# Hybrid attention, retention and MLP layer with adaptive normalisation

A Trainium2 kernel in raw Bass, and a series of changes to it. Each change is traced through the code, then its result is given.

Weight tiles arrive from the Sync queue into two slots of `w_raw`; the Scalar engine writes their high part to `w_hi` (`wo_hi` for the second output part) and counts `s_whi`, the Vector engine (GpSimd for tiles 0 and 1) writes the remainder to `w_lo` (`wo_lo`) and counts `s_wlo`, and the Tensor engine multiplies each tile in three passes over the high and low parts of its other operand, such as `act_hi` and `act_lo`. During the 22 projection tiles the last four modulation vectors, the query-key norm and 16 attention units (8 token blocks by 2 key-value groups) are worked in between the products; the last unit ends in the output product. The output product runs in two parts, the first (`OUT_A`) interleaved with eight retention blocks, the second, which also takes the end of the last block, followed by the MLP. SBUF buffers are placed by hand and share addresses at different times, so only semaphore waits order the accesses of different engines.

## The inputs

The reference program's inputs, by name, type and shape:

~~~text
x: float32 [1, 1024, 1024]
c: float32 [1, 1024]
norm1_g: float32 [1, 1024]
norm2_g: float32 [1, 1024]
w_ada: float32 [1, 1024, 6144]
b_ada: float32 [1, 6144]
w_in: float32 [1, 1024, 2816]
q_norm_g: float32 [1, 64]
k_norm_g: float32 [1, 64]
sinks: float32 [1, 8]
ret_norm_g: float32 [1, 512]
w_out: float32 [1, 1024, 1024]
w_mlp1: float32 [1, 1024, 4096]
w_mlp2: float32 [1, 4096, 1024]
~~~

## The kernel

This version passes the check below. Parts that the changes do not touch are left out, as marked.

~~~python
from contextlib import ExitStack
import concourse.bass as bass
from concourse import mybir
F32 = mybir.dt.float32
F32R = mybir.dt.float32r
ALU = mybir.AluOpType
ACT = mybir.ActivationFunctionType
AX_X = mybir.AxisListType.X
P = 128
D = 1024
S = 1024
KT = D // P
NB = S // P
HALF = 512
HEAD = 64
NQ, NKV = 8, 2
GQA = NQ // NKV
RH = 4
FF = 4 * D
EPS = 1e-6
IN_W = 2816
TK, TV, TQ, RQ, RK, RG, RV = 0, 1, 2, 6, 10, 14, 18
N_PROJ = IN_W // P
N_OUT = D // P
XS = 4
QUARTERS = 4
HK = KT // 2
T_A = N_PROJ
T_B = T_A + N_OUT
T_M = T_B + N_OUT
N_TILES = T_M + QUARTERS * 2 * KT
SLOPES = [2.0 ** (-8.0 * (h + 1) / NQ) for h in range(NQ)]
MASKED = 1e33
C_ID, C_ONE, C_BLK, C_DIST, C_DEC, C_QDEC, C_KDEC = 0, 128, 256, 384, 640, 1152, 1664
C_CHUNK = 1668
C_W = 1672
# ... lines 37 to 54 left out
def hybrid_layer(nc, x, c, norm1_g, norm2_g, w_ada, b_ada, w_in, q_norm_g, k_norm_g, sinks,
                 ret_norm_g, w_out, w_mlp1, w_mlp2, consts, x_spill, out):
    ctx = ExitStack()
    with ctx:
        KB = 1024
        BASE = 16512
        ACTS, REG, WTS, TMP = BASE, BASE + 64 * KB, BASE + 160 * KB, BASE + 184 * KB
        def at(name, shape, off, dt=F32):
            return nc.alloc_sbuf_tensor_at(name, [P] + shape, dt, offset=off)
# ... lines 64 to 86 left out
        TMPB = o
        assert TMPB + 16 * KB <= 229368, TMPB + 16 * KB - 229368
        xin = at("xin", [XS, D], REG)
        xt = at("xt", [KT, S], REG + 44 * KB)
        acc = at("acc", [4 * D], REG + 80 * KB)
        wada1 = [at(f"wada1_{k}", [2 * D], off) for k, off in enumerate(
            [REG + (4 * XS + 8 * i) * KB for i in range(3)] + [REG + 88 * KB] + [ACTS + 8 * i * KB for i in range(4)])]
        wada2 = at("wada2", [2, D], REG)
        diag = at("diag", [NB, P], TMPB)
# ... lines 96 to 100 left out
        pr = [at("pr0", [GQA, 2 * P], TMPB), at("pr1", [GQA, 2 * P], TMPB + 4 * KB)]
        prt = at("prt", [2, GQA * P], TMPB + 8 * KB)
        vnat = at("vnat", [NB, P], TMPB + 12 * KB)
        kdn = at("kdn", [RH, P], TMPB)
        rvn = at("rvn", [RH, P], TMPB + 2 * KB)
        inn = at("inn", [RH, P], TMPB + 4 * KB)
        qd = at("qd", [RH, P], TMPB + 6 * KB)
        st = [at(f"st{i}", [RH, P], TMPB + (8 + 2 * i) * KB) for i in range(2)]
        onr = at("onr", [RH, P], TMPB + 12 * KB)
        rvl = at("rvl", [RH, P], TMPB + 14 * KB)
        wo_hi = at("wo_hi", [N_OUT, HK, P], REG + 32 * KB, F32R)
        wo_lo = at("wo_lo", [N_OUT, HK, P], REG + 48 * KB, F32R)
        sq2 = at("sq2", [2, HALF], REG + 80 * KB)
        sqa = at("sqa", [2, HALF], REG + 84 * KB)
# ... lines 115 to 121 left out
        ps = ctx.enter_context(nc.psum_tensor("ps", [P, 8, HALF], F32))
# ... lines 123 to 126 left out
        HALVES = [slice(0, HALF), slice(HALF, S)]
        def flat(ap):
            return ap.rearrange("p a b -> p (a b)")
        def bank_pair(slot):
            return flat(ps[:, 2 * slot:2 * slot + 2, :])
        def tile_of(tensor, m):
            return flat(tensor[:, bass.ds(m, 1), :])
        def tokens(n):
            return slice(n * P, (n + 1) * P)
        def sem(name):
            return ctx.enter_context(nc.semaphore(name))
        s_cst, s_vrow, s_sink = sem("consts_loaded"), sem("vectors_loaded"), sem("sinks_loaded")
        s_c, s_id = sem("c_loaded"), sem("identity_loaded")
        s_xin = [sem(f"x_loaded_{n}") for n in range(NB)]
        s_wada1 = [sem(f"w_ada1_loaded_{k}") for k in range(KT)]
        s_wada2 = [sem(f"w_ada2_loaded_{i}") for i in range(2)]
        s_raw = [sem("raw_loaded_0"), sem("raw_loaded_1")]
        s_spill, s_out = sem("x_spilled"), [sem("out_stored_0"), sem("out_stored_1")]
        s_last = sem("last_tile_stored")
        s_back = [sem(f"x_back_{m}") for m in range(KT)]
        s_whi, s_wlo = sem("w_hi_ready"), sem("w_lo_ready")
        s_mmp, s_mma, s_mmb, s_mmm = (sem(n) for n in ("proj_done", "out_a_done", "out_b_done", "mlp_done"))
        s_evp, s_eva, s_evb, s_evm = (sem(n) for n in ("proj_stored", "out_a_added", "out_b_added", "mlp_evacuated"))
        s_vt, s_ct = sem("vec_transposed"), sem("c_act_ready")
        s_xtp, s_xt, s_ssq, s_sd = sem("x_transposed"), sem("xt_ready"), sem("x_squares"), sem("x_sd")
        s_diag, s_hnp = sem("diag_ready"), sem("x_scaled_transposed")
        s_acc, s_adat, s_adar, s_ada = (sem("ada_partial_done"), sem("ada_turned"), sem("ada_banks_read"), sem("ada_ready"))
        s_hn, s_v1, s_hi1, s_act1, s_act1p = (sem("x_over_rms"), sem("modulated"), sem("modulated_hi"),
                                              sem("modulated_lo_by_vector"), sem("modulated_lo_by_pool"))
        s_dve = sem("vector_step")
        s_sqb, s_qss, s_sdq, s_riq, s_qn = (sem("qk_squares"), sem("qk_sums"), sem("qk_sd"), sem("qk_rms_inverse"),
                                            sem("qk_normed"))
        s_gate = sem("ret_gate_ready")
        s_vtr, s_vn = sem("v_transposed"), sem("v_natural")
        s_sc, s_add, s_nm, s_exp, s_pn = (sem("scores_done"), sem("scores_biased"), sem("neg_max_ready"),
                                          sem("exp_done"), sem("probs_ready"))
        s_pt, s_pe, s_pv, s_ao = (sem("probs_transposed"), sem("probs_t_ready"), sem("attention_done"),
                                  sem("attention_stored"))
        s_ahi, s_amix = sem("attention_hi"), sem("attention_split")
        s_rt, s_rvn, s_kdn = sem("ret_kv_transposed"), sem("ret_v_natural"), sem("ret_k_natural")
        s_in, s_inn, s_qd = sem("inner_done"), sem("inner_decayed"), sem("q_decayed")
        s_o, s_kv, s_st = sem("ret_out_done"), sem("ret_kv_done"), sem("state_ready")
        s_var, s_rsd, s_nmr, s_on = sem("ret_var"), sem("ret_sd"), sem("ret_norm_terms"), sem("ret_normed")
        s_ot, s_rvl, s_rhi, s_rmix = sem("ret_transposed"), sem("ret_gated"), sem("ret_hi"), sem("ret_split")
# ... lines 171 to 176 left out
        def wait(eng, s, v):
            if not isinstance(v, int) or v > 0:
                eng.wait_ge(s, v)
        def wait_used(eng, t, mlp=False):
            if mlp or (isinstance(t, int) and t >= T_M):
                eng.wait_ge(s_mmm, t - (T_M - 1))
            elif t >= T_A:
                eng.wait_ge(s_mma, 3 if t == T_A else 2 * min(t - T_A + 1, N_OUT))
            elif t >= 0:
                eng.wait_ge(s_mmp, t + 1)
        def n_loads(t):
            return 2 if TQ <= t < TQ + GQA or T_A <= t < T_B else 1
        def loaded(t):
            return 16 * sum(n_loads(v) for v in range(t % 2, t + 1, 2))
        def k_tiles(t):
            return HK if isinstance(t, int) and T_A <= t < T_M else KT
        def pairs(eng, t0, n, step):
            assert t0 >= T_M and t0 + 2 * n < N_TILES
            with eng.Fori(0, n) as i:
                for s in range(2):
                    step(i * 2 + (t0 + s), s, i * 16 + loaded(t0 + s + 1))
        ACC1 = KT + 1
        NU = NB * NKV
        T_ATT = TQ + GQA
        ADA_OPS = 2
        ADA_TURN = {KT * (j + 1) // ADA_OPS + 1: j for j in range(4)}
        assert max(ADA_TURN) < RV and NU == N_PROJ - T_ATT
        OUT_A = [(0, 0), (1, 0), (0, 1), (1, 1)] + [(m, half) for m in range(2, N_OUT) for half in range(2)]
        NORM2_UNITS = {N_OUT + 2: 1, N_OUT + 3: 2, N_OUT + 4: 1, N_OUT + 5: 1, N_OUT + 6: 1, N_OUT + 7: 2}
        assert sum(NORM2_UNITS.values()) == KT
        @block.sync
        def _(sp):
            sp.dma_start(vrow[V_C:V_C + KT, :], c.rearrange("b (t p) -> (b t) p", p=P)).then_inc(s_c, 16)
            sp.dma_start(cst[:, 0:C_ONE], consts[:, 0:C_ONE]).then_inc(s_id, 16)
            for k in range(KT):
                for n in range(2 * k, min(2 * k + 2, NB)):
                    if n >= XS:
                        sp.wait_ge(s_hnp, n - XS + 1)
                        sp.wait_ge(s_xtp, n - XS + 1)
                        sp.wait_ge(s_ssq, n - XS + 1)
                    sp.dma_start(xin[:, n % XS, :], x[0, n * P:(n + 1) * P, :]).then_inc(s_xin[n], 16)
                sp.dma_start(wada1[k][:, :], w_ada[0, k * P:(k + 1) * P, 0:2 * D]).then_inc(s_wada1[k], 16)
            w_in_k = w_in[0].rearrange("(k p) n -> p k n", p=P)
            w_in_q = w_in[0][:, 0:NQ * HEAD].rearrange("(k p) (g n) -> p k g n", p=P, g=NKV)
            w_out_q = w_out[0][0:NQ * HEAD, :].rearrange("(g k d) n -> g d k n", g=NKV, k=GQA)
            w_out_r = w_out[0][NQ * HEAD:, :].rearrange("(k p) n -> p k n", p=P)
            w1_k = w_mlp1[0].rearrange("(k p) n -> p k n", p=P)
            w2_k = w_mlp2[0].rearrange("(q k p) n -> p q k n", p=P, q=QUARTERS)
            def load(slot, src, ks=KT):
                sp.dma_start(w_raw[:, slot, 0:ks, :], src).then_inc(s_raw[slot], 16)
            for t in range(T_M):
                wait(sp, s_wlo, t - 1)
                if TQ <= t < TQ + GQA:
                    for g in range(NKV):
                        col = (t - TQ) * HEAD
                        sp.dma_start(w_raw[:, t % 2, :, g * HEAD:(g + 1) * HEAD],
                                     w_in_q[:, :, g, col:col + HEAD]).then_inc(s_raw[t % 2], 16)
                elif t < N_PROJ:
                    col = NQ * HEAD + t * P if t < TQ else (t + RH) * P if RG <= t < RV else (
                        t - RH) * P if t >= RV else t * P
                    load(t % 2, w_in_k[:, :, col:col + P])
                elif t < T_B:
                    for g in range(NKV):
                        sp.dma_start(w_raw[g * HEAD:(g + 1) * HEAD, t % 2, 0:HK, :],
                                     w_out_q[g][:, :, tokens(t - T_A)]).then_inc(s_raw[t % 2], 16)
                else:
                    load(t % 2, w_out_r[:, :, tokens(t - T_B)], HK)
                if t == 1:
                    sp.dma_start(cst[:, C_ONE:], consts[:, C_ONE:]).then_inc(s_cst, 16)
            for q in range(QUARTERS):
                for first, src in ((T_M + q * 2 * KT, w1_k[:, :, q * D:(q + 1) * D]),
                                   (T_M + (q * 2 + 1) * KT, w2_k[:, q, :, :])):
                    with sp.Fori(0, KT // 2) as i:
                        for s in range(2):
                            sp.wait_ge(s_wlo, i * 2 + (first + s - 1))
                            load(s, src[:, :, bass.ds(i * 2 * P + s * P, P)])
            for half in range(2):
                sp.wait_ge(s_ost, KT + half)
                blocks = slice(half * NB // 2, (half + 1) * NB // 2)
                sp.dma_start(out_t[:, blocks, tokens(KT - 1)], ost[1][:, blocks, :]).then_inc(s_last, 16)
            sp.wait_ge(s_last, 32)
        @block.gpsimd
        def _(pool):
# ... lines 260 to 277 left out
            def load_ada2(u):
                j, k = divmod(u, KT)
                if u >= 2:
                    pool.wait_ge(s_acc, ACC1 + u - 1)
                pool.dma_start(wada2[:, u % 2, :],
                               w_ada[0, k * P:(k + 1) * P, (2 + j) * D:(3 + j) * D]).then_inc(s_wada2[u % 2], 16)
            pool.wait_ge(s_hnp, NB)
            pool.wait_ge(s_ssq, NB)
# ... lines 286 to 290 left out
            def back(m):
                pool.dma_start(x1t[:, m, :], x_spill[m]).then_inc(s_back[m], 16)
# ... lines 293 to 297 left out
            back(3)
            pool.wait_ge(s_sc, NU)
            back(2)
            def q_decayed(n):
                wait(pool, s_o, n)
                pool.tensor_tensor(qd[:, :, :], proj[:, RQ:RQ + RH, tokens(n)],
                                   cst[:, C_QDEC:C_QDEC + RH * P].rearrange("p (h n) -> p h n", h=RH),
                                   ALU.mult).then_inc(s_qd, 1)
            pool.wait_ge(s_evp, RQ + RH)
            pool.wait_ge(s_pt, NU)
            q_decayed(0)
            for m in range(4, KT):
# ... lines 310 to 328 left out
        def _(pe):
            def passes(bank, wh, wl, hi, lo, first, last):
                pe.matmul(bank, wh, hi, start=first, stop=False)
                pe.matmul(bank, wh, lo, start=False, stop=False)
                return pe.matmul(bank, wl, hi, start=False, stop=last)
            def chain(bank, slot, hi, lo, cols, ks, koff=0, before=None, wh=w_hi, wl=w_lo):
                for k in range(ks):
                    if before is not None:
                        before(k)
                    mm = passes(bank, wh[:, slot, k, :], wl[:, slot, k, :], hi[:, koff + k, cols], lo[:, koff + k, cols],
                                k == 0, k == ks - 1)
                return mm
            pe.wait_ge(s_c, 16)
            pe.wait_ge(s_id, 16)
            pe.transpose(ps[:, 6, 0:KT], vrow[V_C:V_C + KT, :], cst[0:KT, C_ID:C_ID + KT]).then_inc(s_vt, 1)
            for n in range(NB + 1):
                if n < NB:
# ... lines 346 to 350 left out
                if n:
                    pe.wait_ge(s_diag, n)
                    wait(pe, s_hn, n - 2)
                    if n == 2:
                        pe.wait_ge(s_ct, 1)
                    for k in range(KT):
                        mm = pe.matmul(ps[:, 4 + 2 * ((n - 1) % 2) + k // 4, tokens(k % 4)],
                                       xin[:, (n - 1) % XS, tokens(k)], diag[:, n - 1, :], start=True, stop=True)
                    mm.then_inc(s_hnp, 1)
            pe.wait_ge(s_vrow, 16 * 8)
            pe.wait_ge(s_hn, NB)
            pe.transpose(ps[:, 7, 0:V_ROWS], vrow[0:V_ROWS, :], cst[0:V_ROWS, C_ID:C_ID + V_ROWS]).then_inc(s_vt, 1)
            def ada_turn(j, bank):
                for m in range(KT):
# ... lines 365 to 378 left out
            def turn_v():
                pe.wait_ge(s_evp, TV + 1)
                for n in range(NB):
                    tr = pe.transpose(ps[:, 6 + n // 4, (n % 4) * P:(n % 4 + 1) * P], proj[:, TV, tokens(n)], ident)
                tr.then_inc(s_vtr, 1)
            def scores(u):
# ... lines 385 to 390 left out
                for p in range(GQA):
                    mm = pe.matmul(ps[:, 4 + p // 2, (p % 2) * 256 + lo:(p % 2) * 256 + 256],
                                   proj[rows, TQ + p, tokens(n)],
                                   proj[rows, TK, (n - 1) * P + lo:(n + 1) * P], start=True, stop=True)
                mm.then_inc(s_sc, 1)
            def probs_turn(u):
                blocks = (0, 1) if u >= NKV else (1,)
                pe.wait_ge(s_pn, u + 1)
                wait(pe, s_ao, u)
                pe.wait_ge(s_adar, 2 + sum(T_ATT + u + 1 >= t for t in ADA_TURN))
                for b in blocks:
                    for p in range(GQA):
                        tr = pe.transpose(ps[:, 6 + b, tokens(p)], pr[u % 2][:, p, b * P:(b + 1) * P], ident)
                tr.then_inc(s_pt, 1)
            def attend(u):
                n, g = divmod(u, NKV)
                pe.wait_ge(s_pe, u + 1)
                if u == 0:
                    pe.wait_ge(s_vn, 1)
                for b in ((0, 1) if n else (1,)):
                    mm = pe.matmul(ps[g * HEAD:(g + 1) * HEAD, 6, :], vnat[:, n - 1 + b, g * HEAD:(g + 1) * HEAD],
                                   prt[:, b, :], start=(b == 0 or n == 0), stop=(b == 1))
                mm.then_inc(s_pv, 1)
            pe.wait_ge(s_wlo, 2)
            pe.wait_ge(s_adar, 2)
# ... lines 416 to 433 left out
            for t in range(2, N_PROJ):
                slot, u = t % 2, t - T_ATT
                pe.wait_ge(s_wlo, t + 1)
                pe.wait_ge(s_evp, t - 1)
                for half in range(2):
                    def before(k):
                        if (half, k) == (0, 4) and t <= T_ATT and t - 1 != TV:
                            qk_sums(t - 1)
                        if (half, k) == (0, 5) and t == TV + 2:
                            turn_v()
                        if (half, k) == (0, 4) and t in ADA_TURN:
                            j = ADA_TURN[t]
                            pe.wait_ge(s_acc, ACC1 + KT * (j + 1))
                            pe.wait_ge(s_vn, 1)
                            wait(pe, s_ao, u - 1)
                            ada_turn(j, 6)
                        if (half, k) == (1, 4) and u >= 1:
                            probs_turn(u - 1)
                    mm = chain(ps[:, 2 * slot + half, :], slot, act_hi, act_lo, HALVES[half], KT, 0, before)
                mm.then_inc(s_mmp, 1)
                if u >= 1:
                    attend(u - 1)
                if u >= 0:
                    scores(u)
            def ret_in(n):
                wait(pe, s_kdn, n)
# ... lines 460 to 466 left out
                if n == 0:
                    pe.wait_ge(s_add, NU)
                for h in range(RH):
                    mm = pe.matmul(ps[:, 4, tokens(h)], proj[:, RK + h, tokens(n)], proj[:, RQ + h, tokens(n)],
                                   start=True, stop=True)
                mm.then_inc(s_in, 1)
            def ret_out(n):
                pe.wait_ge(s_kdn, n + 1)
                pe.wait_ge(s_rvn, n + 1)
                wait(pe, s_st, n)
                if n + 1 < NB:
                    for h in range(RH):
                        mm = pe.matmul(ps[:, 6, tokens(h)], kdn[:, h, :], rvn[:, h, :], start=True, stop=True)
                    mm.then_inc(s_kv, 1)
                pe.wait_ge(s_inn, n + 1)
                pe.wait_ge(s_qd, n + 1)
                wait(pe, s_on, n)
                for h in range(RH):
                    bank = ps[:, 5, tokens(h)]
                    mm = pe.matmul(bank, inn[:, h, :], rvn[:, h, :], start=True, stop=(n == 0))
                    if n:
                        mm = pe.matmul(bank, qd[:, h, :], st[n % 2][:, h, :], start=False, stop=True)
                mm.then_inc(s_o, 1)
            def ret_turn(n):
                pe.wait_ge(s_on, n + 1)
                wait(pe, s_rvl, n)
                for h in range(RH):
                    tr = pe.transpose(ps[:, 7, tokens(h)], onr[:, h, :], ident)
                tr.then_inc(s_ot, 1)
            for i, (m, half) in enumerate(OUT_A):
                if half == 0 or i < 4:
                    pe.wait_ge(s_wlo, T_A + m + 1)
                if i == 0:
                    pe.wait_ge(s_evp, N_PROJ - 1)
                wait(pe, s_eva, i - 1)
                def before(k):
                    if m == 0:
                        pe.wait_ge(s_amix, half * HK + k + 1)
                chain(ps[:, i % 2, :], m % 2, act_hi, act_lo, HALVES[half], HK, 0, before).then_inc(s_mma, 1)
                if i == 0:
                    pe.wait_ge(s_evp, N_PROJ)
                    ret_in(0)
                elif i % 2:
                    n = (i + 1) // 2
                    if n == 1:
                        probs_turn(NU - 1)
                        attend(NU - 1)
                        pe.wait_ge(s_ao, NU)
                    if n >= 2:
                        ret_turn(n - 2)
# ... lines 517 to 519 left out
            def x1_sums(half):
                pe.wait_ge(s_sqa, (half + 1) * KT)
                wait(pe, s_sd2, half)
                pe.matmul(ps[:, 4, :], ones, sqa[:, half, :], start=True, stop=True).then_inc(s_ss2, 1)
            for b in range(2 * N_OUT):
                half, m = divmod(b, N_OUT)
                if half == 0:
                    pe.wait_ge(s_wlo, T_B + m + 1)
                if b < 2:
                    pe.wait_ge(s_eva, 2 * N_OUT - 1 + b)
                elif b < 4:
                    pe.wait_ge(s_kdn if b == 2 else s_rvn, NB)
                wait(pe, s_evb, b - 3)
                if b == 0:
                    pe.wait_ge(s_rmix, NB // 2)
                if b == N_OUT:
                    pe.wait_ge(s_rmix, NB)
                def before(k):
                    if (b, k) == (N_OUT + 1, 1):
                        x1_sums(0)
                chain(ps[:, b % 4, :], m, act_hi, act_lo, HALVES[half], HK, HK, before, wo_hi, wo_lo).then_inc(s_mmb, 1)
                if b == 1:
                    ret_turn(NB - 1)
            def product(t, slot, hi, lo, before=None):
                pe.wait_ge(s_wlo, t + 1)
                pe.wait_ge(s_evm, t - (T_M + 1))
                for half in range(2):
                    mm = chain(ps[:, 2 * slot + half, :], slot, hi, lo, HALVES[half], KT, 0,
                               (lambda k: before(half, k)) if before else None)
                mm.then_inc(s_mmm, 1)
            for half in range(2):
                for s in range(2):
# ... lines 552 to 556 left out
                    if half == 0:
                        pe.wait_ge(s_wlo, T_M + s + 1)
                        if s == 0:
                            pe.wait_ge(s_evb, 2 * N_OUT - 3)
                    if (half, s) == (0, 1):
                        pe.wait_ge(s_evb, 2 * N_OUT)
                    mm = chain(ps[:, 2 * s + half, :], s, act_hi, act_lo, HALVES[half], KT, 0, before)
                    if half == 1:
                        mm.then_inc(s_mmm, 1)
            for q in range(QUARTERS):
                t0 = T_M + q * 2 * KT
# ... lines 568 to 602 left out
        def _(act):
            def split_hi(t, slot, count, mlp=False):
# ... lines 605 to 610 left out
                act.activation(w_hi[:, slot, 0:ks, :], w_raw[:, slot, 0:ks, :], ACT.Copy).then_inc(s_whi, 1)
            def split_next(t):
                split_hi(t + 1, (t + 1) % 2, loaded(t + 1))
            act.wait_ge(s_vt, 1)
            act.activation(ct[:, :], ps[:, 6, 0:KT], ACT.Silu).then_inc(s_ct, 1)
            act.wait_ge(s_dve, 1)
            for n in range(NB + 1):
# ... lines 618 to 633 left out
            for u in range(2 * KT):
                half, k = divmod(u, KT)
                act.wait_ge(s_v1, u + 1)
                act.activation(act_hi[:, k, HALVES[half]], hn[:, k, HALVES[half]], ACT.Copy).then_inc(s_hi1, 1)
            def qk_sd(tile):
                i = 0 if tile == TK else tile - TQ + 1
                for half in range(2):
                    u = 2 * i + half
                    act.wait_ge(s_qss, u + 1)
                    wait(act, s_riq, u - 1)
                    act.activation(sdq[:, half, :], ps[:, 4 + half, :], ACT.Sqrt, bias=eps[:, :],
                                   scale=1.0 / HEAD).then_inc(s_sdq, 1)
            def exps(u):
                i, lo = u % 2, 0 if u >= NKV else P
                act.wait_ge(s_nm, u + 1)
                for p in range(GQA):
                    act.activation(pr[i][:, p, lo:], pr[i][:, p, lo:], ACT.Exp, bias=nm[:, i, p:p + 1],
                                   accum_out=den[:, i, p:p + 1])
                act.activation(ex[:, i, :], es[:, i, :], ACT.Exp).then_inc(s_exp, 1)
            def probs_copy(u):
                b0 = 0 if u >= NKV else 1
                act.wait_ge(s_pt, u + 1)
                wait(act, s_pv, u)
                act.activation(prt[:, b0:, :], ps[:, 6 + b0:8, :], ACT.Copy).then_inc(s_pe, 1)
            def attn_store(u):
                n, g = divmod(u, NKV)
                rows = slice(g * HEAD, (g + 1) * HEAD)
                act.wait_ge(s_pv, u + 1)
                act.activation(proj[rows, TQ:TQ + GQA, tokens(n)], ps[rows, 6, :].rearrange("p (k n) -> p k n", k=GQA),
                               ACT.Copy).then_inc(s_ao, 1)
            def attn_hi(half):
                for k in range(HK):
                    act.wait_ge(s_ao, (half + 1) * NU // 2)
                    act.activation(act_hi[:, k, HALVES[half]], proj[:, TQ + k, HALVES[half]], ACT.Copy).then_inc(s_ahi, 1)
            for t in range(N_PROJ):
                u = t - T_ATT
                if u >= 1:
                    exps(u - 1)
                if t:
                    split_next(t)
                if 0 < t <= T_ATT and t - 1 != TV:
                    qk_sd(t - 1)
                if t == TV + 2:
                    act.wait_ge(s_vtr, 1)
                    act.activation(flat(vnat[:, :, :]), flat(ps[:, 6:8, :]), ACT.Copy).then_inc(s_vn, 1)
                if u >= 1:
                    probs_copy(u - 1)
                if t == 9:
                    act.wait_ge(s_spill, 16 * KT)
                if t == RV:
                    act.wait_ge(s_adat, 6)
                act.wait_ge(s_mmp, t + 1)
                if t == N_PROJ - 1:
                    attn_hi(0)
                act.activation(proj[:, t, :], bank_pair(t % 2), ACT.Silu if RG <= t < RV else ACT.Copy).then_inc(s_evp, 1)
                if t < T_ATT and t != TV:
                    i = 0 if t == TK else t - TQ + 1
                    wait(act, s_qss, 2 * i)
                    act.wait_ge(s_evp, t + 1)
                    for half in range(2):
                        act.activation(sqb[:, half, :], proj[:, t, HALVES[half]], ACT.Square).then_inc(s_sqb, 1)
                if u >= 1:
                    attn_store(u - 1)
            exps(NU - 1)
            split_next(T_A)
            def ret_v(n):
                act.wait_ge(s_rt, n + 1)
                wait(act, s_o, n)
                act.activation(flat(rvn[:, :, :]), ps[:, 3, :], ACT.Copy).then_inc(s_rvn, 1)
            def ret_hi(n):
                act.wait_ge(s_rvl, n + 1)
                act.activation(act_hi[:, HK:, tokens(n)], rvl[:, :, :], ACT.Copy).then_inc(s_rhi, 1)
            def ret_norm(n):
                act.wait_ge(s_var, n + 1)
                act.activation(rsd[:, :], mv[:, :, 1], ACT.Sqrt, bias=eps[:, :]).then_inc(s_rsd, 1)
                act.wait_ge(s_nmr, n + 1)
                wait(act, s_ot, n)
                for h in range(RH):
                    on = act.activation(onr[:, h, :], ps[:, 5, tokens(h)], ACT.Identity,
                                        bias=nmr[:, h:h + 1], scale=rri[:, h:h + 1])
                on.then_inc(s_on, 1)
            ret_v(0)
            probs_copy(NU - 1)
            attn_store(NU - 1)
            attn_hi(1)
            for n in range(1, NB + 1):
                if n < N_OUT - 1:
                    split_next(T_A + n)
                if n >= 2:
                    ret_hi(n - 2)
                if n < NB:
                    ret_v(n)
                if n == N_OUT - 1:
                    act.wait_ge(s_in, NB)
                    act.wait_ge(s_qd, NB)
                    split_next(T_A + n)
                ret_norm(n - 1)
            unit = [0]
            def norm2_sd(half):
                act.wait_ge(s_ss2, half + 1)
                act.activation(sd2[:, half, :], ps[:, 4, :], ACT.Sqrt, bias=eps[:, :], scale=1.0 / D).then_inc(s_sd2, 1)
            def norm2_hi():
                half, k = divmod(unit[0], KT)
                act.wait_ge(s_h2, unit[0] + 1)
                act.activation(act_hi[:, k, HALVES[half]], ht2[:, unit[0] % 2, :], ACT.Identity,
                               bias=ada[:, 3 * KT + k:3 * KT + k + 1]).then_inc(s_hi2, 1)
                unit[0] += 1
            for b in range(2 * N_OUT):
                half, m = divmod(b, N_OUT)
                if b <= N_OUT:
                    split_next(T_B + b)
                if b == 1:
                    ret_hi(NB - 1)
                act.wait_ge(s_evb, b + 1)
                wait(act, s_sqa, b - 1)
                act.activation(sq2[:, b % 2, :], x1t[:, m, HALVES[half]], ACT.Square).then_inc(s_sq2, 1)
                if b == N_OUT + 1:
                    norm2_sd(0)
                for _ in range(NORM2_UNITS.get(b, 0)):
# ... lines 753 to 758 left out
                def step(t, slot, count):
                    split_hi(t + 1, 1 - slot, count, mlp=True)
                    relu_split(t, slot, t - t0, q)
# ... lines 762 to 768 left out
            def down(t, slot, count):
                split_hi(t + 1, 1 - slot, count, mlp=True)
# ... lines 771 to 798 left out
        def _(dve):
            own = [0]
            def link(ins):
                own[0] += 1
                ins.then_inc(s_dve, 1)
                dve.wait_ge(s_dve, own[0])
            def split_lo(t, slot):
# ... lines 806 to 812 left out
                dve.tensor_tensor(w_lo[:, slot, 0:ks, :], w_raw[:, slot, 0:ks, :], w_hi[:, slot, 0:ks, :].bitcast(F32),
                                  ALU.subtract).then_inc(s_wlo, 1)
            def split_next(t):
                split_lo(t + 1, (t + 1) % 2)
            link(dve.memset(eps[:, :], EPS))
            def ada_step(j, k, row, s_row, u):
                dve.wait_ge(s_row, u)
                if k == 0:
                    dve.tensor_scalar(j, row, ct[:, 0:1], None, ALU.mult).then_inc(s_acc, 1)
                else:
                    dve.scalar_tensor_tensor(out=j, in0=row, scalar=ct[:, k:k + 1], in1=j,
                                             op0=ALU.mult, op1=ALU.add).then_inc(s_acc, 1)
            def rms_diag(n):
                dve.wait_ge(s_sd, n + 1)
                link(dve.reciprocal(rs8[:, n:n + 1], sd8[:, n:n + 1]))
                dve.tensor_scalar(diag[:, n, :], ident, rs8[:, n:n + 1], None, ALU.mult).then_inc(s_diag, 1)
            dve.wait_ge(s_id, 16)
            dve.wait_ge(s_ct, 1)
            for k in range(KT):
                for n in range(2 * k, min(2 * k + 2, NB)):
                    rms_diag(n)
                wait(dve, s_acc, k)
                if k < KT - 1:
                    ada_step(acc[:, 0:2 * D], k, wada1[k][:, :], s_wada1[k], 16)
                else:
                    ada_step(acc[:, D:2 * D], k, wada1[k][:, D:2 * D], s_wada1[k], 16)
                    ada_step(acc[:, 0:D], k, wada1[k][:, 0:D], s_wada1[k], 16)
                if k == KT - 3:
                    dve.wait_ge(s_vt, 2)
                    link(dve.tensor_copy(vec[:, :], ps[:, 7, 0:V_ROWS]))
                    link(dve.tensor_scalar(qg8[:, :], vec[:, V_QG:V_QG + 1], HEAD ** -0.5, None, ALU.mult))
                    dve.wait_ge(s_sink, 16)
                    link(dve.tensor_scalar(nsink[:, :], sink[:, :], -1.0, None, ALU.mult))
            def ada_vector(j, bank, turned):
                dst = ada[:, j * KT:(j + 1) * KT]
                dve.wait_ge(s_adat, turned)
                dve.tensor_reduce(dst, ps[:, bank:bank + 2, :].rearrange("p b (m r) -> p (b m) r", r=P), AX_X,
                                  ALU.add).then_inc(s_adar, 1)
                dve.wait_ge(s_adar, turned)
                bias = vec[:, V_BADA + j * KT:V_BADA + (j + 1) * KT]
                if j in (1, 4):
                    gain, a = (V_N1, a1) if j == 1 else (V_N2, a2)
                    link(dve.scalar_tensor_tensor(out=dst, in0=dst, scalar=1.0, in1=bias, op0=ALU.add, op1=ALU.add))
                    link(dve.tensor_tensor(a[:, :], dst, vec[:, gain:gain + KT], ALU.mult))
                else:
                    link(dve.tensor_tensor(dst, dst, bias, ALU.add))
# ... lines 859 to 874 left out
            low1(2 * KT - 1)
            def qk_norm(tile):
                i = 0 if tile == TK else tile - TQ + 1
                gain = vec[:, V_KG:V_KG + 1] if tile == TK else qg8[:, 0:1]
                for half in range(2):
                    u = 2 * i + half
                    dve.wait_ge(s_sdq, u + 1)
                    wait(dve, s_qn, u - 1)
                    dve.reciprocal(riq[:, half, :], sdq[:, half, :]).then_inc(s_riq, 1)
                    dve.wait_ge(s_riq, u + 1)
                    dve.scalar_tensor_tensor(out=proj[:, tile, HALVES[half]], in0=proj[:, tile, HALVES[half]], scalar=gain,
                                             in1=riq[:, half, :], op0=ALU.mult, op1=ALU.mult).then_inc(s_qn, 1)
            def bias_max(u):
                g, i, lo = u % NKV, u % 2, 0 if u >= NKV else P
                dve.wait_ge(s_sc, u + 1)
                wait(dve, s_pt, u - 1)
                for p in range(GQA):
                    ad = dve.scalar_tensor_tensor(
                        out=pr[i][:, p, lo:], in0=dist[:, lo:], scalar=-SLOPES[g * GQA + p],
                        in1=ps[:, 4 + p // 2, (p % 2) * 256 + lo:(p % 2) * 256 + 256], op0=ALU.mult, op1=ALU.add)
                ad.then_inc(s_add, 1)
                dve.wait_ge(s_add, u + 1)
                link(dve.tensor_reduce(mx[:, i, :], pr[i][:, :, lo:], AX_X, ALU.max))
                heads = slice(g * GQA, (g + 1) * GQA)
                link(dve.scalar_tensor_tensor(out=nm[:, i, :], in0=mx[:, i, :], scalar=-1.0, in1=nsink[:, heads],
                                              op0=ALU.mult, op1=ALU.min))
                dve.tensor_tensor(es[:, i, :], nm[:, i, :], sink[:, heads], ALU.add).then_inc(s_nm, 1)
            def normalise(u):
                i, lo = u % 2, 0 if u >= NKV else P
                dve.wait_ge(s_exp, u + 1)
                link(dve.tensor_tensor(den[:, i, :], den[:, i, :], ex[:, i, :], ALU.add))
                link(dve.reciprocal(rd[:, i, :], den[:, i, :]))
                for p in range(GQA):
                    pn = dve.tensor_scalar(pr[i][:, p, lo:], pr[i][:, p, lo:], rd[:, i, p:p + 1], None, ALU.mult)
                pn.then_inc(s_pn, 1)
            def attn_lo(half):
                for k in range(HK):
                    dve.wait_ge(s_ahi, half * HK + k + 1)
                    dve.tensor_tensor(act_lo[:, k, HALVES[half]], proj[:, TQ + k, HALVES[half]],
                                      act_hi[:, k, HALVES[half]].bitcast(F32), ALU.subtract).then_inc(s_amix, 1)
            def ada_step2(a):
                j, k = divmod(a, KT)
                dve.wait_ge(s_acc, ACC1 + a)
                ada_step(acc[:, j * D:(j + 1) * D], k, wada2[:, a % 2, :], s_wada2[a % 2], 16 * (a // 2 + 1))
            for t in range(N_PROJ):
                u = t - T_ATT
                a = ADA_OPS * (t - 1)
                if 0 <= a < 4 * KT:
                    ada_step2(a)
                if u >= 1:
                    normalise(u - 1)
                if t:
                    dve.wait_ge(s_wlo, 2)
                    split_next(t)
                if 0 < t <= T_ATT and t - 1 != TV:
                    qk_norm(t - 1)
                if t in ADA_TURN:
                    j = 2 + ADA_TURN[t]
                    ada_vector(j, 6, j + 1)
                if 0 <= a < 4 * KT:
                    ada_step2(a + 1)
                if u >= 0:
                    bias_max(u)
            def ret_k(n):
                dve.wait_ge(s_rt, n + 1)
                wait(dve, s_o, n)
                kdec = cst[:, C_KDEC:C_KDEC + RH].unsqueeze(2).broadcast_to([P, RH, P])
                dve.tensor_tensor(kdn[:, :, :], ps[:, 2, :].rearrange("p (h n) -> p h n", h=RH), kdec,
                                  ALU.mult).then_inc(s_kdn, 1)
            def ret_inner(n):
                dve.wait_ge(s_in, n + 1)
                dve.tensor_tensor(flat(inn[:, :, :]), ps[:, 4, :], cst[:, C_DEC:C_DEC + RH * P],
                                  ALU.mult).then_inc(s_inn, 1)
            def ret_state(n):
                dve.wait_ge(s_kv, n + 1)
                wait(dve, s_o, n)
                new, old = st[(n + 1) % 2], st[n % 2]
# ... lines 952 to 975 left out
            def ret_gate(n):
                dve.wait_ge(s_ot, n + 1)
                wait(dve, s_rmix, n)
                dve.tensor_tensor(rvl[:, :, :], ps[:, 7, :].rearrange("p (h n) -> p h n", h=RH),
                                  proj[:, RG:RG + RH, tokens(n)], ALU.mult).then_inc(s_rvl, 1)
            def ret_lo(n):
                dve.wait_ge(s_rhi, n + 1)
                dve.tensor_tensor(act_lo[:, HK:, tokens(n)], rvl[:, :, :], act_hi[:, HK:, tokens(n)].bitcast(F32),
                                  ALU.subtract).then_inc(s_rmix, 1)
            def add_a(i):
                m, half = OUT_A[i]
                if half == 0:
                    dve.wait_ge(s_back[m], 16)
                dve.wait_ge(s_mma, i + 1)
                dve.scalar_tensor_tensor(out=x1t[:, m, HALVES[half]], in0=ps[:, i % 2, :],
                                         scalar=ada[:, 2 * KT + m:2 * KT + m + 1], in1=x1t[:, m, HALVES[half]],
                                         op0=ALU.mult, op1=ALU.add).then_inc(s_eva, 1)
            attn_lo(0)
            normalise(NU - 1)
            split_next(T_A)
            add_a(0)
            ret_k(0)
            add_a(1)
            dve.wait_ge(s_pt, NU)
            ret_inner(0)
            attn_lo(1)
            for n in range(1, NB + 1):
                if n < N_OUT - 1:
                    split_next(T_A + n)
                if n >= 2:
                    ret_gate(n - 2)
                if n < NB:
                    ret_state(n - 1)
                ret_stats(n - 1)
# ... lines 1010 to 1016 left out
                if n == 1:
                    dve.wait_ge(s_evp, RG + RH)
                    for h in range(RH):
                        dve.tensor_scalar(proj[:, RG + h, :], proj[:, RG + h, :], vec[:, V_RET + h:V_RET + h + 1],
                                          None, ALU.mult).then_inc(s_gate, 1)
                    dve.wait_ge(s_gate, RH)
                if n < NB:
                    add_a(2 * n)
                if n == N_OUT - 1:
                    split_next(T_A + n)
                if n < NB:
                    add_a(2 * n + 1)
            unit = [0]
# ... lines 1030 to 1048 left out
            for b in range(2 * N_OUT):
                half, m = divmod(b, N_OUT)
                if b <= N_OUT:
                    split_next(T_B + b)
                dve.wait_ge(s_mmb, b + 1)
                dve.scalar_tensor_tensor(out=x1t[:, m, HALVES[half]], in0=ps[:, b % 4, :],
                                         scalar=ada[:, 2 * KT + m:2 * KT + m + 1], in1=x1t[:, m, HALVES[half]],
                                         op0=ALU.mult, op1=ALU.add).then_inc(s_evb, 1)
                if b == 1:
                    ret_gate(NB - 1)
                    ret_lo(NB - 1)
                for _ in range(NORM2_UNITS.get(b, 0)):
                    norm2_unit()
            norm2_lo(KT - 1)
            for _ in range(KT):
# ... lines 1064 to 1074 left out
                def step(t, slot, count):
                    split_lo(t + 1, 1 - slot)
                    square_split(t, t - t0, q)
# ... lines 1078 to 1112 left out
_INS = ["x", "c", "norm1_g", "norm2_g", "w_ada", "b_ada", "w_in", "q_norm_g", "k_norm_g", "sinks", "ret_norm_g",
        "w_out", "w_mlp1", "w_mlp2"]
def kernel(**inputs):
# ... lines 1116 to 1120 left out
    for name in _INS:
        a = np.ascontiguousarray(inputs[name])
        arrays[f"in_{name}_dram"] = a
        args.append(nc.dram_tensor(f"in_{name}_dram", a.shape, mybir.dt.from_np(a.dtype), kind="ExternalInput").ap())
    arrays["shape_constants"] = shape_constants()
    args.append(nc.dram_tensor("shape_constants", (P, C_W), F32, kind="ExternalInput").ap())
    args.append(nc.dram_tensor("x_spill", (KT, P, S), F32, kind="Internal").ap())
    args.append(nc.dram_tensor("out_0_dram", (1, S, D), F32, kind="ExternalOutput").ap())
# ... lines 1129 to 1132 left out
~~~

## The check

Each version is built for the chip and then run in the instruction-level simulator with its race detector on. The run must end, and the outputs must be finite and agree with the reference within bounds. A version can fail by a data race (a PSUM bank conflict among them), a semaphore race, a deadlock, NaN or inf, wrong values, a read of memory that it has not written, or a refusal by the build. The simulator fills memory that was never written with NaN and refuses most reads of bytes that still belong to an earlier tile.

## Change 1, to the kernel above

This one passes the check and is taken as given; some later changes start from it.

~~~diff
--- before.py
+++ after.py
@@ -138,7 +138,7 @@
         s_cst, s_vrow, s_sink = sem("consts_loaded"), sem("vectors_loaded"), sem("sinks_loaded")
         s_c, s_id = sem("c_loaded"), sem("identity_loaded")
         s_xin = [sem(f"x_loaded_{n}") for n in range(NB)]
-        s_wada1 = [sem(f"w_ada1_loaded_{k}") for k in range(KT)]
+        s_wada1 = [sem(f"w_ada1_loaded_{k}") for k in range(KT + 1)]
         s_wada2 = [sem(f"w_ada2_loaded_{i}") for i in range(2)]
         s_raw = [sem("raw_loaded_0"), sem("raw_loaded_1")]
         s_spill, s_out = sem("x_spilled"), [sem("out_stored_0"), sem("out_stored_1")]
@@ -156,7 +156,7 @@
         s_dve = sem("vector_step")
         s_sqb, s_qss, s_sdq, s_riq, s_qn = (sem("qk_squares"), sem("qk_sums"), sem("qk_sd"), sem("qk_rms_inverse"),
                                             sem("qk_normed"))
-        s_gate = sem("ret_gate_ready")
+        s_gate, s_last0 = sem("ret_gate_ready"), sem("last_proj_first_half_done")
         s_vtr, s_vn = sem("v_transposed"), sem("v_natural")
         s_sc, s_add, s_nm, s_exp, s_pn = (sem("scores_done"), sem("scores_biased"), sem("neg_max_ready"),
                                           sem("exp_done"), sem("probs_ready"))
~~~

## Change 2, on top of change 1

~~~diff
--- before.py
+++ after.py
@@ -215,7 +215,11 @@
                         sp.wait_ge(s_xtp, n - XS + 1)
                         sp.wait_ge(s_ssq, n - XS + 1)
                     sp.dma_start(xin[:, n % XS, :], x[0, n * P:(n + 1) * P, :]).then_inc(s_xin[n], 16)
-                sp.dma_start(wada1[k][:, :], w_ada[0, k * P:(k + 1) * P, 0:2 * D]).then_inc(s_wada1[k], 16)
+                if k < KT - 1:
+                    sp.dma_start(wada1[k][:, :], w_ada[0, k * P:(k + 1) * P, 0:2 * D]).then_inc(s_wada1[k], 16)
+            for j in (1, 0):
+                sp.dma_start(wada1[KT - 1][:, j * D:(j + 1) * D],
+                             w_ada[0, (KT - 1) * P:KT * P, j * D:(j + 1) * D]).then_inc(s_wada1[KT - j], 16)
             w_in_k = w_in[0].rearrange("(k p) n -> p k n", p=P)
             w_in_q = w_in[0][:, 0:NQ * HEAD].rearrange("(k p) (g n) -> p k g n", p=P, g=NKV)
             w_out_q = w_out[0][0:NQ * HEAD, :].rearrange("(g k d) n -> g d k n", g=NKV, k=GQA)
@@ -450,6 +454,8 @@
                         if (half, k) == (1, 4) and u >= 1:
                             probs_turn(u - 1)
                     mm = chain(ps[:, 2 * slot + half, :], slot, act_hi, act_lo, HALVES[half], KT, 0, before)
+                    if (t, half) == (N_PROJ - 1, 0):
+                        mm.then_inc(s_last0, 1)
                 mm.then_inc(s_mmp, 1)
                 if u >= 1:
                     attend(u - 1)
@@ -538,7 +544,7 @@
                     if (b, k) == (N_OUT + 1, 1):
                         x1_sums(0)
                 chain(ps[:, b % 4, :], m, act_hi, act_lo, HALVES[half], HK, HK, before, wo_hi, wo_lo).then_inc(s_mmb, 1)
-                if b == 1:
+                if b == 2:
                     ret_turn(NB - 1)
             def product(t, slot, hi, lo, before=None):
                 pe.wait_ge(s_wlo, t + 1)
@@ -669,10 +675,10 @@
                 u = t - T_ATT
                 if u >= 1:
                     exps(u - 1)
+                if 0 < t <= T_ATT and t - 1 != TV:
+                    qk_sd(t - 1)
                 if t:
                     split_next(t)
-                if 0 < t <= T_ATT and t - 1 != TV:
-                    qk_sd(t - 1)
                 if t == TV + 2:
                     act.wait_ge(s_vtr, 1)
                     act.activation(flat(vnat[:, :, :]), flat(ps[:, 6:8, :]), ACT.Copy).then_inc(s_vn, 1)
@@ -1020,6 +1026,7 @@
                         dve.tensor_scalar(proj[:, RG + h, :], proj[:, RG + h, :], vec[:, V_RET + h:V_RET + h + 1],
                                           None, ALU.mult).then_inc(s_gate, 1)
                     dve.wait_ge(s_gate, RH)
+                    split_next(T_A + n)
                 if n < NB:
                     add_a(2 * n)
                 if n == N_OUT - 1:
@@ -1054,7 +1061,7 @@
                 dve.scalar_tensor_tensor(out=x1t[:, m, HALVES[half]], in0=ps[:, b % 4, :],
                                          scalar=ada[:, 2 * KT + m:2 * KT + m + 1], in1=x1t[:, m, HALVES[half]],
                                          op0=ALU.mult, op1=ALU.add).then_inc(s_evb, 1)
-                if b == 1:
+                if b == 2:
                     ret_gate(NB - 1)
                     ret_lo(NB - 1)
                 for _ in range(NORM2_UNITS.get(b, 0)):
~~~

The change loads the last `wada1` tile as two halves, increments `s_last0`, moves `qk_sd`, `ret_turn(NB - 1)`, `ret_gate(NB - 1)` and `ret_lo(NB - 1)`, and inserts a Vector `split_next(T_A + n)` after the `s_gate` wait. Two things are to be checked: whether each `ada_step` on `wada1[KT - 1]` awaits the load of the columns it reads, and whether `s_wlo` rises exactly once per weight tile.

The Sync queue now fills `wada1[KT - 1]` with two DMAs: columns `D:2 * D` (`j` = 1) add 16 to `s_wada1[7]`, and columns `0:D` (`j` = 0), issued second, add 16 to `s_wada1[8]`. The Vector engine's branch for `k == KT - 1` is untouched. Its two `ada_step` calls both pass `s_wada1[k], 16`, which is `s_wada1[7]`.

The first step reads `D:2 * D` and matches its load. The second reads `wada1[k][:, 0:D]` after a wait that only the other half's load satisfies; the DMA that writes those columns signals `s_wada1[8]`, which the step does not ask for. The read of `wada1[7]` is unordered against that write, a data race.

`s_wlo` is faulty as well. In the Vector retention loop `n < N_OUT - 1` already calls `split_next(T_A + n)` at `n == 1`, and the inserted line calls it again, so tile 24 counts twice and the wait for 26 that guards tile 25 passes early. That loop comes after the whole projection loop, so the `wada1` read is met first.

Verdict: it fails with a data race.

Result: the version failed with a data race.

~~~text
RaceCondition: Single-core race (core 0)
READ(wada1_7_93) without proper synchronization with prior op WRITE(wada1_7_93) that updates w_ada1_loaded_8 to 16, but this READ only waited on w_ada1_loaded_8 >= 0. The prior op is SDMA packets on HWDGE queue of SP (qSPDynamicHW) engines 0,1,2,3,4,5,6,7,8,9,10,11,12,13,14,15 (#18 on engine 0).
Prior Instruction I-158 :  SP DMACopy out=[dt.float32@wada1_7_93_set:[[2048, 128], [1, 1024]]] in=[dt.float32@in_w_ada_dram_set+5505024:[[6144, 128], [1, 1024]]] queue=qSPDynamicHW mode=Copy oob_is_err=True cce_op=AluOpType.bypass single_packet=False ant_dge_precooked=True  update:S[w_ada1_loaded_8]+=16
[cut]
~~~

## Change 3, on top of change 1

~~~diff
--- before.py
+++ after.py
@@ -215,7 +215,11 @@
                         sp.wait_ge(s_xtp, n - XS + 1)
                         sp.wait_ge(s_ssq, n - XS + 1)
                     sp.dma_start(xin[:, n % XS, :], x[0, n * P:(n + 1) * P, :]).then_inc(s_xin[n], 16)
-                sp.dma_start(wada1[k][:, :], w_ada[0, k * P:(k + 1) * P, 0:2 * D]).then_inc(s_wada1[k], 16)
+                if k < KT - 1:
+                    sp.dma_start(wada1[k][:, :], w_ada[0, k * P:(k + 1) * P, 0:2 * D]).then_inc(s_wada1[k], 16)
+            for j in (1, 0):
+                sp.dma_start(wada1[KT - 1][:, j * D:(j + 1) * D],
+                             w_ada[0, (KT - 1) * P:KT * P, j * D:(j + 1) * D]).then_inc(s_wada1[KT - j], 16)
             w_in_k = w_in[0].rearrange("(k p) n -> p k n", p=P)
             w_in_q = w_in[0][:, 0:NQ * HEAD].rearrange("(k p) (g n) -> p k g n", p=P, g=NKV)
             w_out_q = w_out[0][0:NQ * HEAD, :].rearrange("(g k d) n -> g d k n", g=NKV, k=GQA)
@@ -450,6 +454,8 @@
                         if (half, k) == (1, 4) and u >= 1:
                             probs_turn(u - 1)
                     mm = chain(ps[:, 2 * slot + half, :], slot, act_hi, act_lo, HALVES[half], KT, 0, before)
+                    if (t, half) == (N_PROJ - 1, 0):
+                        mm.then_inc(s_last0, 1)
                 mm.then_inc(s_mmp, 1)
                 if u >= 1:
                     attend(u - 1)
@@ -538,7 +544,7 @@
                     if (b, k) == (N_OUT + 1, 1):
                         x1_sums(0)
                 chain(ps[:, b % 4, :], m, act_hi, act_lo, HALVES[half], HK, HK, before, wo_hi, wo_lo).then_inc(s_mmb, 1)
-                if b == 1:
+                if b == 2:
                     ret_turn(NB - 1)
             def product(t, slot, hi, lo, before=None):
                 pe.wait_ge(s_wlo, t + 1)
@@ -669,10 +675,10 @@
                 u = t - T_ATT
                 if u >= 1:
                     exps(u - 1)
+                if 0 < t <= T_ATT and t - 1 != TV:
+                    qk_sd(t - 1)
                 if t:
                     split_next(t)
-                if 0 < t <= T_ATT and t - 1 != TV:
-                    qk_sd(t - 1)
                 if t == TV + 2:
                     act.wait_ge(s_vtr, 1)
                     act.activation(flat(vnat[:, :, :]), flat(ps[:, 6:8, :]), ACT.Copy).then_inc(s_vn, 1)
@@ -682,9 +688,10 @@
                     act.wait_ge(s_spill, 16 * KT)
                 if t == RV:
                     act.wait_ge(s_adat, 6)
+                if t == N_PROJ - 1:
+                    act.wait_ge(s_last0, 1)
+                    attn_hi(0)
                 act.wait_ge(s_mmp, t + 1)
-                if t == N_PROJ - 1:
-                    attn_hi(0)
                 act.activation(proj[:, t, :], bank_pair(t % 2), ACT.Silu if RG <= t < RV else ACT.Copy).then_inc(s_evp, 1)
                 if t < T_ATT and t != TV:
                     i = 0 if t == TK else t - TQ + 1
@@ -717,7 +724,7 @@
             attn_store(NU - 1)
             attn_hi(1)
             for n in range(1, NB + 1):
-                if n < N_OUT - 1:
+                if 1 < n < N_OUT - 1:
                     split_next(T_A + n)
                 if n >= 2:
                     ret_hi(n - 2)
@@ -728,6 +735,8 @@
                     act.wait_ge(s_qd, NB)
                     split_next(T_A + n)
                 ret_norm(n - 1)
+                if n == 1:
+                    split_next(T_A + n)
             unit = [0]
             def norm2_sd(half):
                 act.wait_ge(s_ss2, half + 1)
@@ -742,7 +751,7 @@
                 half, m = divmod(b, N_OUT)
                 if b <= N_OUT:
                     split_next(T_B + b)
-                if b == 1:
+                if b == 2:
                     ret_hi(NB - 1)
                 act.wait_ge(s_evb, b + 1)
                 wait(act, s_sqa, b - 1)
@@ -836,7 +845,7 @@
                     ada_step(acc[:, 0:2 * D], k, wada1[k][:, :], s_wada1[k], 16)
                 else:
                     ada_step(acc[:, D:2 * D], k, wada1[k][:, D:2 * D], s_wada1[k], 16)
-                    ada_step(acc[:, 0:D], k, wada1[k][:, 0:D], s_wada1[k], 16)
+                    ada_step(acc[:, 0:D], k, wada1[k][:, 0:D], s_wada1[k + 1], 16)
                 if k == KT - 3:
                     dve.wait_ge(s_vt, 2)
                     link(dve.tensor_copy(vec[:, :], ps[:, 7, 0:V_ROWS]))
@@ -923,16 +932,18 @@
                     ada_step2(a)
                 if u >= 1:
                     normalise(u - 1)
+                if 0 < t <= T_ATT and t - 1 != TV:
+                    qk_norm(t - 1)
                 if t:
                     dve.wait_ge(s_wlo, 2)
                     split_next(t)
-                if 0 < t <= T_ATT and t - 1 != TV:
-                    qk_norm(t - 1)
                 if t in ADA_TURN:
                     j = 2 + ADA_TURN[t]
                     ada_vector(j, 6, j + 1)
                 if 0 <= a < 4 * KT:
                     ada_step2(a + 1)
+                if t == N_PROJ - 1:
+                    attn_lo(0)
                 if u >= 0:
                     bias_max(u)
             def ret_k(n):
@@ -990,7 +1001,6 @@
                 dve.scalar_tensor_tensor(out=x1t[:, m, HALVES[half]], in0=ps[:, i % 2, :],
                                          scalar=ada[:, 2 * KT + m:2 * KT + m + 1], in1=x1t[:, m, HALVES[half]],
                                          op0=ALU.mult, op1=ALU.add).then_inc(s_eva, 1)
-            attn_lo(0)
             normalise(NU - 1)
             split_next(T_A)
             add_a(0)
@@ -1000,7 +1010,7 @@
             ret_inner(0)
             attn_lo(1)
             for n in range(1, NB + 1):
-                if n < N_OUT - 1:
+                if 1 < n < N_OUT - 1:
                     split_next(T_A + n)
                 if n >= 2:
                     ret_gate(n - 2)
@@ -1020,6 +1030,7 @@
                         dve.tensor_scalar(proj[:, RG + h, :], proj[:, RG + h, :], vec[:, V_RET + h:V_RET + h + 1],
                                           None, ALU.mult).then_inc(s_gate, 1)
                     dve.wait_ge(s_gate, RH)
+                    split_next(T_A + n)
                 if n < NB:
                     add_a(2 * n)
                 if n == N_OUT - 1:
@@ -1054,7 +1065,7 @@
                 dve.scalar_tensor_tensor(out=x1t[:, m, HALVES[half]], in0=ps[:, b % 4, :],
                                          scalar=ada[:, 2 * KT + m:2 * KT + m + 1], in1=x1t[:, m, HALVES[half]],
                                          op0=ALU.mult, op1=ALU.add).then_inc(s_evb, 1)
-                if b == 1:
+                if b == 2:
                     ret_gate(NB - 1)
                     ret_lo(NB - 1)
                 for _ in range(NORM2_UNITS.get(b, 0)):
~~~

The change halves the last `wada1` load, runs `attn_hi(0)` and `attn_lo(0)` during the last projection, and reorders `split_next`, the query-key norm and the last retention block. Two things are to be checked: whether the first halves of `act_hi` and `act_lo` are overwritten only after the last projection's reads of them, and whether the moved `split_next(T_A + n)` calls leave no cycle of waits between the engines.

`attn_hi(0)` and `attn_lo(0)` write `act_hi` and `act_lo` in columns 0 to 511. Projection 21 reads those columns only in its chain for `half` 0, whose last matmul raises `s_last0`. The Trainium skill's page "TensorE: Matmul & The Clock Gate" states that matmuls complete in program order, so `act.wait_ge(s_last0, 1)` puts every such read before `attn_hi(0)`. `attn_lo(0)` waits for `s_ahi`, hence comes later still. The chain for `half` 1 reads columns 512 to 1023.

Tile 24 is split once per engine: both loops skip `n == 1` at their top. The Scalar call follows `ret_norm(0)`; the Vector call follows `s_gate`, whose 4 increments are its own. Behind that call iteration 1 holds only `add_a(2)` and `add_a(3)`. The Tensor engine first asks for `s_wlo` at 25 at `i == 4`; products 0 to 3 use tiles 22 and 23 and need `s_eva` at 2, given before the loop. Retention step `n` = 1 follows `i == 1`. Scalar split, Vector split and product 4 form a line. The last block's moved calls all stand at `b == 2`, on the Scalar and Vector engines behind `split_next(T_B + b)`.

Verdict: it passes the check.

Result: the version passed the check.

## Change 4, on top of change 3

~~~diff
--- before.py
+++ after.py
@@ -937,13 +937,13 @@
                 if t:
                     dve.wait_ge(s_wlo, 2)
                     split_next(t)
+                if 0 < t <= T_ATT and t - 1 != TV:
+                    qk_norm(t - 1)
                 if t in ADA_TURN:
                     j = 2 + ADA_TURN[t]
                     ada_vector(j, 6, j + 1)
                 if 0 <= a < 4 * KT:
                     ada_step2(a + 1)
-                if t == N_PROJ - 1:
-                    attn_lo(0)
                 if u >= 0:
                     bias_max(u)
             def ret_k(n):
~~~

In the Vector engine's projection loop the change inserts a `qk_norm(t - 1)` call after `split_next(t)` and removes the `attn_lo(0)` call. Two things are to be checked: whether `qk_norm` scales each query and key tile of `proj` exactly once, and whether `s_amix` still reaches every count awaited before the output product reads `act_lo`.

The version it starts from already calls `qk_norm(t - 1)` ahead of `split_next(t)`, so the inserted call is a second one for every query and key tile. At `t == 1` the tile is `TK`, `i` is 0 and `u` takes 0 and 1; the first call leaves `s_riq` and `s_qn` at 2. The second call writes `riq[:, 0, :]` again, an increment towards 3, yet `dve.wait_ge(s_riq, u + 1)` asks for 1 and passes at once. The `scalar_tensor_tensor` behind it reads `riq` unordered against that reciprocal. The Trainium skill's page "VectorE: DVE Perf Modes" states that the DRAIN after every op does not make a same-engine read-after-write safe. This is a data race, and `proj` is scaled twice besides.

`s_amix` loses 4 of its 8 increments. Product `i == 0` waits for `s_amix` at 1, while the Vector engine stands in `add_a(0)` for `s_mma` at 1, ahead of `attn_lo(1)`: each waits for the other. That circle lies behind the projection loop, so the race at `t == 1` is met first.

Verdict: it fails with a data race.

Result: the version failed with a data race.

~~~text
RaceCondition: Single-core race (core 0)
READ(riq_100) without proper synchronization with prior op WRITE(riq_100) which is DVE instruction #69, but this READ is only synchronized with DVE instructions through #66.
Prior Instruction I-5904 : DVE Reciprocal wait:S[qk_sd]>=1 out=[dt.float32@riq_100_set:[[1024, 128], [1, 512]]] in=[dt.float32@sdq_99_set:[[1024, 128], [1, 512]]]  update:S[qk_rms_inverse]++1
[cut]
~~~
